# A change to a kernel

A Trainium2 kernel in Tile. Each change is traced through the code before it is run; then its result is given, and at the end why.

## The inputs

From the reference program:

~~~python
D_MODEL = 1024
BATCH = 1
SEQ = 512
DEPTH = 1
D_MIX = D_MODEL
D_A = D_MIX // 2
D_B = D_MIX - D_A
A_GROUPS = 8
A_GROUP_DIM = D_A // A_GROUPS
CHUNK = 128
B_HEADS = 8
HEAD_DIM = D_B // B_HEADS
DILATED_BRANCHES = ((128, 1), (512, 4), (2048, 16))
ROPE_THETA = 10000.0
D_IN = 2 * D_A + 3 * D_B
N_KEYS = 128
N_EXPERTS = N_KEYS * N_KEYS
PEER_HEADS = 8
PEER_TOPK = 16
D_KEY = 256
PEER_TOKEN_BLOCK = 128
EPS = 1e-6
kernel_name = "hybrid_gmlp_dilated_attn_peer_block"
_drawn_inputs = setup_inputs
def setup_inputs(seed: int = 0) -> dict:
    key = jax.random.key(seed)
    ks = jax.random.split(key, 17)
    f32 = jnp.float32
    n = lambda k, shape: jax.random.normal(k, shape, dtype=f32)
    return {
        "x": n(ks[0], (BATCH, SEQ, D_MODEL)),
        "norm1_g": 1.0 + 0.02 * n(ks[1], (DEPTH, D_MODEL)),
        "w_in": n(ks[2], (DEPTH, D_MODEL, D_IN)) * D_MODEL ** -0.5,
        "ln_v_g": 1.0 + 0.02 * n(ks[3], (DEPTH, D_A)),
        "ln_v_b": 0.02 * n(ks[4], (DEPTH, D_A)),
        "w_spatial": n(ks[5], (DEPTH, A_GROUPS, CHUNK, CHUNK)) * CHUNK ** -0.5,
        "b_spatial": 0.02 * n(ks[6], (DEPTH, A_GROUPS, CHUNK)),
        "out_norm_a_g": 1.0 + 0.02 * n(ks[7], (DEPTH, D_A)),
        "out_norm_b_g": 1.0 + 0.02 * n(ks[8], (DEPTH, D_B)),
        "w_out": n(ks[9], (DEPTH, D_MIX, D_MODEL)) * D_MIX ** -0.5,
        "norm2_g": 1.0 + 0.02 * n(ks[10], (DEPTH, D_MODEL)),
        "w_query": n(ks[11], (DEPTH, D_MODEL, PEER_HEADS * D_KEY)) * D_MODEL ** -0.5,
        "sub_keys": n(ks[12], (DEPTH, 2, N_KEYS, D_KEY // 2)) * (D_KEY // 2) ** -0.5,
        "expert_u": n(ks[13], (DEPTH, N_EXPERTS, D_MODEL)) * D_MODEL ** -0.5,
        "expert_v": n(ks[14], (DEPTH, N_EXPERTS, D_MODEL)) * PEER_HEADS ** -0.5,
        "final_norm_g": 1.0 + 0.02 * n(ks[15], (D_MODEL,)),
    }
def setup_inputs(seed=0):
    import zlib
    import numpy as np
    out = dict(_drawn_inputs(seed))
    spreads = {}
    factors = {'ln_v_g': 11.64,
     'ln_v_b': 11.308,
     'b_spatial': 10.383,
     'out_norm_a_g': 10.807,
     'out_norm_b_g': 11.117,
     'norm2_g': 10.246,
     'final_norm_g': 8.192}
    for name, (base, spread) in spreads.items():
        noise = np.random.default_rng([zlib.crc32(name.encode()), seed]).standard_normal(out[name].shape)
        drawn = base * np.exp(spread * noise) if base else spread * noise
        out[name] = __import__('jax').numpy.asarray(drawn.astype(out[name].dtype))
    for name, factor in factors.items():
        out[name] = (out[name] * factor).astype(out[name].dtype)
    return out
~~~

## The kernel

This version passes the check below.

~~~python
from contextlib import ExitStack
import concourse.bass as bass
import concourse.tile as tile
from concourse import mybir
from concourse.masks import make_identity
from concourse._compat import with_exitstack
F32 = mybir.dt.float32
F32R = mybir.dt.float32r
F16 = mybir.dt.float16
BF16 = mybir.dt.bfloat16
I32 = mybir.dt.int32
U32 = mybir.dt.uint32
AF = mybir.ActivationFunctionType
ALU = mybir.AluOpType
AX = mybir.AxisListType
PSUM = bass.MemoryType.PSUM
DRAM = bass.MemoryType.DRAM
NB = 4
DB = 3
DT = DB * 128
KT = 8
H = 8
HD = 64
TOPK = 16
NK = 128
EPS = 1e-6
NEG = -1.0e30
GRID = ((0, 1, 16), (1, 1, 8), (2, 2, 5), (4, 4, 3), (8, 8, 1))
NCAND = sum(n * m for _, n, m in GRID)
WTOK = 32
NWC = DT // WTOK
WG = 4
RING = 27
AHEAD = 22
GSCALE = 32768.0
UVB = 4
@with_exitstack
def peer_block(ctx: ExitStack, tc: tile.TileContext, A, out, dbg=None):
    nc = tc.nc
    V, S, G, T, Q = nc.vector, nc.scalar, nc.gpsimd, nc.tensor, nc.sync
    def dump(name, ap):
        if dbg is not None and name in dbg:
            Q.dma_start(dbg[name], ap)
    keep = ctx.enter_context(tc.tile_pool(name="keep", bufs=1))
    tpool = ctx.enter_context(tc.tile_pool(name="tpool", bufs=KT))
    upool = ctx.enter_context(tc.tile_pool(name="upool", bufs=2))
    pu = ctx.enter_context(tc.tile_pool(name="pu", bufs=2, space=PSUM))
    dram = ctx.enter_context(tc.tile_pool(name="dram", bufs=1, space=DRAM))
    ident = keep.tile([128, 128], F32, name="ident")
    make_identity(nc, ident)
    iota = keep.tile([128, 128], F32, name="iota")
    G.iota(iota, pattern=[[1, 128]], base=0, channel_multiplier=0, allow_small_or_imprecise_dtypes=True)
    eps = keep.tile([128, 1], F32, name="eps")
    G.memset(eps, EPS)
    xlast = keep.tile([128, 1024], F32, name="xlast")
    xd = dram.tile([DB, 128, 1024], F32, name="xd")
    wd = dram.tile([NWC, 128, NK, WTOK], F32, name="wd")
    def rstd_of(pool, src, n, scr):
        ss = pool.tile([128, 1], F32, name="ss", bufs=4)
        S.activation(scr, src, AF.Square, accum_out=ss)
        sd = pool.tile([128, 1], F32, name="sd", bufs=4)
        S.activation(sd, ss, AF.Sqrt, bias=eps, scale=1.0 / n)
        rs = pool.tile([128, 1], F32, name="rs", bufs=4)
        V.reciprocal(rs, sd)
        return rs
    def split(hi, lo, src, sub):
        S.copy(hi, src)
        sub.tensor_tensor(lo, src, hi.bitcast(F32), op=ALU.subtract)
    def to_T(psp, srcs, gain):
        res = []
        for k, blocks in enumerate(srcs):
            ps = psp.tile([128, 512], F32, name="tr", bufs=2)
            for b in range(NB):
                T.transpose(ps[:, b * 128:(b + 1) * 128], blocks[b], ident)
            hi = tpool.tile([128, 512], F32R, name="thi")
            lo = tpool.tile([128, 512], F32R, name="tlo")
            S.activation(hi, ps, AF.Copy, scale=gain[:, k:k + 1])
            V.scalar_tensor_tensor(lo, ps, gain[:, k:k + 1], hi.bitcast(F32), op0=ALU.mult, op1=ALU.subtract)
            res.append((hi, lo))
        return res
    pr_ctx = ExitStack()
    pr = pr_ctx.enter_context(tc.tile_pool(name="pr", bufs=1, space=PSUM))
    tr_ctx = ExitStack()
    tk = tr_ctx.enter_context(tc.tile_pool(name="tk", bufs=1))
    x1 = [tk.tile([128, 1024], F32, name=f"x1_{b}") for b in range(DB)] + [xlast]
    gains = tk.tile([128, 3, KT], F32, name="gains")
    Q.dma_start(gains, A["gains"])
    for b in range(NB):
        Q.dma_start(x1[b], A["x"][b * 128:(b + 1) * 128, :])
    rope = tk.tile([128, NB, 3, 32], F32, name="rope")
    Q.dma_start(rope, A["rope"])
    mask = tk.tile([128, NB, 512], F32, name="mask")
    xs = []
    for b in range(NB):
        t = tk.tile([128, 1024], F32, name="xs", bufs=4)
        rs = rstd_of(tk, x1[b], 1024, t)
        V.tensor_scalar(t, x1[b], rs, None, op0=ALU.mult)
        xs.append(t)
    hT = to_T(pr, [[xs[b][:, k * 128:(k + 1) * 128] for b in range(NB)] for k in range(KT)], gains[:, 0])
    def proj(lhs, w, n):
        ps = [pr.tile([128, 512], F32, name="acc", bufs=4) for _ in range(NB)]
        for k in range(KT):
            raw = tk.tile([128, 512], F32, name="wraw", bufs=3)
            Q.dma_start(raw, w[k * 128:(k + 1) * 128, n * 512:(n + 1) * 512])
            whi = tk.tile([128, 512], F32R, name="whi", bufs=3)
            wlo = tk.tile([128, 512], F32R, name="wlo", bufs=3)
            split(whi, wlo, raw, V)
            hi, lo = lhs[k]
            for b in range(NB):
                c = slice(b * 128, (b + 1) * 128)
                T.matmul(ps[b], hi[:, c], whi, start=(k == 0), stop=False)
                T.matmul(ps[b], hi[:, c], wlo, start=False, stop=False)
                T.matmul(ps[b], lo[:, c], whi, start=False, stop=(k == KT - 1))
        return ps
    qkT = {}
    for nm, n in (("q", 2), ("k", 3)):
        ps = proj(hT, A["w_in"], n)
        rot = []
        for b in range(NB):
            p4 = ps[b].rearrange("p (h s c) -> p h s c", h=H, s=2)
            t1 = tk.tile([128, H, 2, 32], F32, name="t1", tag="w1", bufs=2)
            t2 = tk.tile([128, H, 2, 32], F32, name="t2", tag="w2", bufs=2)
            V.tensor_tensor(t1, p4, rope[:, b, None, None, 0, :].to_broadcast([128, H, 2, 32]), op=ALU.mult)
            for s in range(2):
                V.tensor_tensor(t2[:, :, s, :], p4[:, :, 1 - s, :],
                                rope[:, b, None, 1 + s, :].to_broadcast([128, H, 32]), op=ALU.mult)
            r = tk.tile([128, 512], F32, name="rot", bufs=4)
            G.tensor_tensor(r, t1.rearrange("p h s c -> p (h s c)"), t2.rearrange("p h s c -> p (h s c)"), op=ALU.add)
            rot.append(r)
        qkT[nm] = []
        for j in range(4):
            pt = pr.tile([128, 512], F32, name="tr", bufs=2)
            for b in range(NB):
                T.transpose(pt[:, b * 128:(b + 1) * 128], rot[b][:, j * 128:(j + 1) * 128], ident)
            hi = tk.tile([128, 512], F32R, name=f"{nm}Th{j}")
            lo = tk.tile([128, 512], F32R, name=f"{nm}Tl{j}")
            split(hi, lo, pt, V)
            qkT[nm].append((hi, lo))
    ps = proj(hT, A["w_in"], 4)
    vs = []
    for b in range(NB):
        t = tk.tile([128, 512], F32, name=f"v{b}")
        S.copy(t, ps[b])
        vs.append(t)
    Q.dma_start(mask, A["mask"])
    lnp = tk.tile([128, 2, 512], F32, name="lnp", tag="g2")
    Q.dma_start(lnp, A["ln"].rearrange("(o a) n -> o a n", o=1).to_broadcast([128, 2, 512]))
    ps = proj(hT, A["w_in"], 1)
    va = []
    for b in range(NB):
        t = tk.tile([128, 512], F32, name="va", tag="rot", bufs=4)
        sm = tk.tile([128, 3], F32, name="lnsum", bufs=4)
        S.activation(t, ps[b], AF.Gelu_apprx_tanh, accum_out=sm[:, 0:1])
        V.tensor_scalar(sm[:, 1:2], sm[:, 0:1], -1.0 / 512, None, op0=ALU.mult)
        sq = tk.tile([128, 512], F32, name="scr", bufs=2)
        S.activation(sq, t, AF.Square, bias=sm[:, 1:2], accum_out=sm[:, 2:3])
        sd = tk.tile([128, 2], F32, name="lnsd", bufs=4)
        S.activation(sd[:, 0:1], sm[:, 2:3], AF.Sqrt, bias=eps, scale=1.0 / 512)
        V.reciprocal(sd[:, 1:2], sd[:, 0:1])
        V.tensor_scalar(t, t, sm[:, 1:2], sd[:, 1:2], op0=ALU.add, op1=ALU.mult)
        G.tensor_tensor(t, t, lnp[:, 0, :], op=ALU.mult)
        G.tensor_tensor(t, t, lnp[:, 1, :], op=ALU.add)
        va.append(t)
    ps = proj(hT, A["w_in"], 0)
    ua = tk.tile([128, NB, 512], F32, name="ua")
    for b in range(NB):
        S.activation(ua[:, b, :], ps[b], AF.Gelu_apprx_tanh)
    bo = []
    for i in range(NB):
        po = pr.tile([128, 512], F32, name="acc", bufs=4)
        l8 = tk.tile([128, 2, H], F32, name="l8", bufs=2)
        for h in range(H):
            rows = slice((h % 2) * 64, (h % 2) * 64 + 64)
            pss = pu.tile([128, 512], F32, name="pu")
            qh, ql = (t[rows, i * 128:(i + 1) * 128] for t in qkT["q"][h // 2])
            kh, kl = (t[rows, :] for t in qkT["k"][h // 2])
            T.matmul(pss, qh, kh, start=True, stop=False)
            T.matmul(pss, qh, kl, start=False, stop=False)
            T.matmul(pss, ql, kh, start=False, stop=True)
            sm = tk.tile([128, 512], F32, name="sm", tag="w1", bufs=2)
            mx = tk.tile([128, 2], F32, name="mx", bufs=4)
            V.tensor_tensor_reduce(sm, pss, mask[:, i, :], op0=ALU.add, op1=ALU.max, scale=HD ** -0.5,
                                   scalar=-3.0e38, accum_out=mx[:, 0:1])
            V.tensor_scalar(mx[:, 1:2], mx[:, 0:1], -1.0, None, op0=ALU.mult)
            S.activation(sm, sm, AF.Exp, bias=mx[:, 1:2], accum_out=l8[:, 0, h:h + 1])
            pt = pr.tile([128, 512], F32, name="tr", bufs=2)
            for j in range(NB):
                T.transpose(pt[:, j * 128:(j + 1) * 128], sm[:, j * 128:(j + 1) * 128], ident)
            st = tk.tile([128, 512], F32, name="st", tag="w2", bufs=2)
            S.copy(st, pt)
            for j in range(NB):
                T.matmul(po[:, h * HD:(h + 1) * HD], st[:, j * 128:(j + 1) * 128], vs[j][:, h * HD:(h + 1) * HD],
                         start=(j == 0), stop=(j == NB - 1))
        V.reciprocal(l8[:, 1, :], l8[:, 0, :])
        t = tk.tile([128, 512], F32, name="bo", tag="xs", bufs=4)
        V.tensor_tensor(t.rearrange("p (h c) -> p h c", h=H), po.rearrange("p (h c) -> p h c", h=H),
                        l8[:, 1, :, None].to_broadcast([128, H, HD]), op=ALU.mult)
        bo.append(t)
    wsp = tk.tile([128, 8, 128], F32, name="wsp")
    Q.dma_start(wsp, A["w_sp"])
    bsp = tk.tile([128, 8], F32, name="bsp")
    Q.dma_start(bsp, A["b_sp"])
    for g in range(8):
        pm = pr.tile([128, 512], F32, name="tr", bufs=2)
        for b in range(NB):
            T.matmul(pm[:, b * 64:(b + 1) * 64], wsp[:, g, :], va[b][:, g * 64:(g + 1) * 64], start=True, stop=True)
        us = ua[:, :, g * 64:(g + 1) * 64]
        V.scalar_tensor_tensor(us, pm[:, :256].rearrange("p (b c) -> p b c", b=NB), bsp[:, g:g + 1], us,
                               op0=ALU.add, op1=ALU.mult)
    sc = tk.tile([128, 512], F32, name="scr", bufs=2)
    for b in range(NB):
        for t in (ua[:, b, :], bo[b]):
            rs = rstd_of(tk, t, 512, sc)
            V.tensor_scalar(t, t, rs, None, op0=ALU.mult)
    mT = to_T(pr, [[ua[:, b, k * 128:(k + 1) * 128] for b in range(NB)] for k in range(4)]
              + [[bo[b][:, k * 128:(k + 1) * 128] for b in range(NB)] for k in range(4)], gains[:, 1])
    for n in range(2):
        ps = proj(mT, A["w_out"], n)
        for b in range(NB):
            c = slice(n * 512, (n + 1) * 512)
            V.tensor_tensor(x1[b][:, c], ps[b], x1[b][:, c], op=ALU.add)
    xs = []
    for b in range(NB):
        t = tk.tile([128, 1024], F32, name="xs", bufs=4)
        rs = rstd_of(tk, x1[b], 1024, t)
        V.tensor_scalar(t, x1[b], rs, None, op0=ALU.mult)
        xs.append(t)
    h2T = to_T(pr, [[xs[b][:, k * 128:(k + 1) * 128] for b in range(NB)] for k in range(KT)], gains[:, 2])
    g2 = tk.tile([128, 1024], F32, name="g2", tag="g2")
    Q.dma_start(g2, A["g2"].rearrange("(o n) -> o n", o=1).to_broadcast([128, 1024]))
    h2 = []
    for b in range(DB, NB):
        t = keep.tile([128, 1024], F32, name=f"h2_{b}")
        V.tensor_tensor(t, xs[b], g2, op=ALU.mult)
        h2.append(t)
        dump("h2", t)
    for b in range(DB):
        Q.dma_start(xd[b], x1[b])
    tr_ctx.close()
    ctx.enter_context(tc.manual_schedule())
    ring = ctx.enter_context(tc.tile_pool(name="ring", bufs=RING))
    gp = ctx.enter_context(tc.tile_pool(name="gp", bufs=1))
    rt_ctx = ExitStack()
    rt = rt_ctx.enter_context(tc.tile_pool(name="rt", bufs=1))
    iota_b = gp.tile([128, NK], BF16, name="iota_b")
    V.tensor_copy(iota_b, iota)
    NQ = 2 * H
    raws, parts = {}, {}
    def load(i):
        if i < NQ + NK:
            raws[i] = upool.tile([128, KT, 128], F32, name="uraw")
            Q.dma_start(raws[i], A["w_q"][i] if i < NQ else A["uT"][i - NQ])
    def part(i):
        if i < NQ + NK:
            hi = upool.tile([128, KT, 128], F32R, name="uhi")
            lo = upool.tile([128, KT, 128], F32R, name="ulo")
            split(hi, lo, raws.pop(i), G)
            parts[i] = (hi, lo)
    def product(i, n):
        hi, lo = parts.pop(i)
        ps = pu.tile([128, 512], F32, name="pu")
        o = ps[:, :n]
        for k in range(KT):
            T.matmul(o, hi[:, k, :], h2T[k][0][:, :n], start=(k == 0), stop=False)
            yield None
            T.matmul(o, hi[:, k, :], h2T[k][1][:, :n], start=False, stop=False)
            yield None
        for k in range(KT):
            T.matmul(o, lo[:, k, :], h2T[k][0][:, :n], start=False, stop=(k == KT - 1))
            yield o if k == KT - 1 else None
    load(0)
    load(1)
    part(0)
    keys = rt.tile([128, 2, NK], F32, name="keys")
    Q.dma_start(keys, A["keysT"])
    scg = gp.tile([128, H, 2, NK], F32, name="scg")
    dense = (rt.tile([128, H, DB, 2, TOPK], F32, name="s16"), rt.tile([128, H, DB, 2, TOPK], U32, name="i16"))
    late = (gp.tile([128, H, 1, 2, TOPK], F32, name="gs16"), gp.tile([128, H, 1, 2, TOPK], U32, name="gi16"))
    def top16(m, ix, s):
        V.max(m[:, 0:8], s)
        V.max_index(ix[:, 0:8], m[:, 0:8], s)
        V.match_replace(s, m[:, 0:8], s, NEG)
        V.max(m[:, 8:16], s)
        V.max_index(ix[:, 8:16], m[:, 8:16], s)
    thr, lens = [], []
    for a0, na, nb_ in GRID:
        for a in range(na):
            thr.append(sum(lens))
            lens.append(nb_)
    def candidates(pool, lists, h):
        s16 = lists[0]
        nb = s16.shape[2]
        cand = pool.tile([128, nb, NCAND], F32, name="cand", bufs=2)
        pos = 0
        for a0, na, nb_ in GRID:
            sh = [128, nb, na, nb_]
            V.tensor_tensor(cand[:, :, pos:pos + na * nb_].rearrange("p h (a b) -> p h a b", a=na),
                            s16[:, h, :, 0, a0:a0 + na, None].to_broadcast(sh),
                            s16[:, h, :, 1, None, 0:nb_].to_broadcast(sh), op=ALU.add)
            pos += na * nb_
        return cand
    def decode(pool, lists, ci, outs):
        _, nh, nb, _ = PK = list(ci.shape)
        n = nh * nb
        tl = lambda nm: pool.tile(PK, F32, name=nm)
        cf, ra, rb, mk = tl("cf"), tl("ra"), tl("rb"), tl("mk")
        V.tensor_copy(cf, ci)
        V.tensor_scalar(ra, cf, float(thr[8] - 1), 0.0, op0=ALU.subtract, op1=ALU.max)
        V.tensor_copy(rb, cf)
        for a in range(1, 8):
            V.scalar_tensor_tensor(ra, cf, thr[a] - 0.5, ra, op0=ALU.is_ge, op1=ALU.add)
            V.tensor_scalar(mk, cf, thr[a] - 0.5, float(thr[a] - thr[a - 1]), op0=ALU.is_ge, op1=ALU.mult)
            V.tensor_tensor(rb, rb, mk, op=ALU.subtract)
        V.scalar_tensor_tensor(rb, cf, thr[8] - 0.5, rb, op0=ALU.is_lt, op1=ALU.mult)
        fi = pool.tile([128, nh, nb, 2, TOPK], F32, name="fi")
        V.tensor_copy(fi, lists)
        yield
        io = iota[:, None, None, 0:TOPK].to_broadcast([128, n, TOPK, TOPK])
        ohs = []
        for r in (rb, ra):
            oh = pool.tile([128, nh, nb, TOPK, TOPK], BF16, name="oh", bufs=2)
            V.tensor_tensor(oh.rearrange("p h b r c -> p (h b) r c"),
                            r.rearrange("p h b k -> p (h b) k")[:, :, :, None].to_broadcast([128, n, TOPK, TOPK]),
                            io, op=ALU.is_equal)
            ohs.append(oh)
        for p, oh, eng in ((1, ohs[0], G), (0, ohs[1], V)):
            for h in range(nh):
                eng.tensor_tensor(oh[:, h], oh[:, h], fi[:, h, :, p, None, :].to_broadcast([128, nb, TOPK, TOPK]),
                                  op=ALU.mult)
        V.tensor_reduce(outs[0], ohs[1], axis=AX.X, op=ALU.add)
        yield
        V.tensor_reduce(outs[1], ohs[0], axis=AX.X, op=ALU.add)
        yield
    def softmax(pool, top, g):
        PK = list(top.shape)
        V.tensor_tensor(g, top, top[:, :, :, 0:1].to_broadcast(PK), op=ALU.subtract)
        yield
        S.activation(g, g, AF.Exp)
        yield
        sm = pool.tile([128, 2, PK[1], PK[2]], F32, name="gsum")
        V.tensor_reduce(sm[:, 0], g, axis=AX.X, op=ALU.add)
        V.reciprocal(sm[:, 1], sm[:, 0])
        V.tensor_tensor(g, g, sm[:, 1, :, :, None].to_broadcast(PK), op=ALU.mult)
        yield
    HG = (3, 3, 2)
    route = [rt.tile([128, DB, H, TOPK], F32, name=f"route{i}") for i in range(3)]
    by_head = [r.rearrange("p b h k -> p h b k") for r in route]
    top = rt.tile([128, H, DB, TOPK], F32, name="top")
    ci = rt.tile([128, H, DB, TOPK], U32, name="ci")
    qTs = {}
    def query(c):
        load(c + 2)
        part(c + 1)
        for o in product(c, 512):
            pass
        qTs[c] = rt.tile([128, 512], F32, name="qT", bufs=2)
        S.copy(qTs[c], o)
    def scores(c):
        h, p = divmod(c, 2)
        ps = pr.tile([128, 512], F32, name="tr", bufs=2)
        qT = qTs.pop(c)
        for b in range(NB):
            T.matmul(ps[:, b * 128:(b + 1) * 128], qT[:, b * 128:(b + 1) * 128], keys[:, p, :], start=True, stop=True)
        sc = rt.tile([128, DB, NK], F32, name="sc", bufs=3)
        S.copy(sc.rearrange("p b k -> p (b k)"), ps[:, :DT])
        S.copy(scg[:, h, p, :], ps[:, DT:])
        for b in range(DB):
            top16(dense[0][:, h, b, p, :], dense[1][:, h, b, p, :], sc[:, b, :])
    cands = {}
    steps = []
    def step():
        while steps:
            if next(steps[0], True) is None:
                return
            steps.pop(0)
    def pick_head(h):
        cand = cands.pop(h)
        for b in range(DB):
            top16(top[:, h, b, :], ci[:, h, b, :], cand[:, b, :])
        h0 = 0
        for n in HG:
            if h == h0 + n - 1:
                steps.append(decode(rt, dense[1][:, h0:h0 + n], ci[:, h0:h0 + n], [r[:, h0:h0 + n] for r in by_head]))
            h0 += n
    for c in range(NQ + 1):
        if c < NQ:
            query(c)
        step()
        if c >= 1:
            scores(c - 1)
            if (c - 1) % 2 == 1:
                cands[(c - 1) // 2] = candidates(rt, dense, (c - 1) // 2)
            elif c > 1:
                pick_head((c - 1) // 2 - 1)
    acts = {}
    prog = {"u": 0, "gen": None, "gelu": None}
    def flush():
        if prog["gelu"] is not None:
            e, o = prog["gelu"]
            acts[e] = ring.tile([128, DT], F32, name="act")
            S.activation(acts[e], o, AF.Gelu_apprx_tanh)
            prog["gelu"] = None
    def ahead(n, limit):
        while n > 0:
            if prog["gen"] is None:
                if prog["u"] >= min(limit, NK):
                    return
                i = prog["u"] + NQ
                load(i + 2)
                part(i + 1)
                prog["gen"] = product(i, DT)
            o = next(prog["gen"])
            n -= 1
            if o is not None:
                flush()
                prog["gelu"] = (prog["u"], o)
                prog["gen"] = None
                prog["u"] += 1
    while steps:
        step()
    pick_head(H - 1)
    gating = softmax(rt, top, by_head[2])
    FIRST = 72
    next(gating)
    for _ in range(3):
        ahead(FIRST // 3, AHEAD)
        next(gating, None)
        step()
        flush()
    tsc = {}
    def turn(b):
        rows = []
        for nm, t, scale in (("i1T", route[0], 1.0), ("i2T", route[1], 1.0), ("gT", route[2], GSCALE)):
            ps = pr.tile([128, 512], F32, name="tr", bufs=2)
            T.transpose(ps[:, :128], t[:, b].rearrange("p h k -> p (h k)"), ident)
            r = rt.tile([128, 128], F32, name=nm, bufs=2)
            S.activation(r, ps[:, :128], AF.Copy, scale=scale)
            rows.append(r)
        i1T, i2T, gT = rows
        n2 = rt.tile([128, 128], F32, name="n2", bufs=2)
        V.tensor_scalar(n2, i2T, -1.0, None, op0=ALU.mult)
        gw = rt.tile([128, 128, 2], F16, name="gw", bufs=2)
        V.tensor_copy(gw[:, :, 1], gT)
        V.tensor_tensor(gw[:, :, 0], gT, gw[:, :, 1], op=ALU.subtract)
        tsc[b] = (i1T, i2T, n2, gw.rearrange("p t s -> p (t s)").bitcast(F32))
    turn(0)
    NACT, NPOOL = 2, 3
    def hots(t8):
        b, t0 = divmod(t8 * 8, 128)
        i1T, i2T, n2, gw = tsc[b]
        a = rt.tile([128, 8, NK], F32, name="oha", tag="oh", bufs=2)
        c = rt.tile([128, 8, NK], BF16, name="ohb", bufs=2)
        d = rt.tile([128, NACT, NK], BF16, name="ohd", bufs=2)
        for j in range(NACT):
            S.activation(d[:, j, :], iota_b, AF.Abs, bias=n2[:, t0 + j:t0 + j + 1])
        S.activation(c[:, 0:NACT, :], d, AF.Relu, bias=1.0, scale=-1.0)
        for j in range(NACT, 8):
            eng = G if j < NACT + NPOOL else V
            eng.tensor_scalar(c[:, j, :], iota_b, i2T[:, t0 + j:t0 + j + 1], None, op0=ALU.is_equal)
        for j in range(8):
            V.tensor_scalar(a[:, j, :], iota, i1T[:, t0 + j:t0 + j + 1], gw[:, t0 + j:t0 + j + 1],
                            op0=ALU.is_equal, op1=ALU.mult)
        return a.rearrange("p t k -> p (t k)").bitcast(F16).rearrange("p (t k s) -> p t k s", t=8, s=2), c
    N8 = DT // 8
    per = WTOK // 8
    wst = None
    hot = hots(0)
    evac = []
    def put():
        for ps, dst in evac:
            S.activation(dst, ps.rearrange("p t k -> p k t"), AF.Copy, scale=1.0 / GSCALE)
        evac.clear()
    for t8 in range(N8):
        a, c = hot
        if t8 % per == 0:
            wst = rt.tile([128, NK, WTOK], F32, name="wst", bufs=2)
        new = []
        for q in range(2):
            pw = pr.tile([128, 4, NK], F32, name="acc", bufs=4)
            for j in range(4):
                for s in (1, 0):
                    T.matmul(pw[:, j, :], c[:, 4 * q + j, :], a[:, 4 * q + j, :, s], start=(s == 1), stop=(s == 0))
            t0 = (t8 % per) * 8 + 4 * q
            new.append((pw, wst[:, :, t0:t0 + 4]))
            ahead((AHEAD * 24 - FIRST) // (2 * N8) + 1, AHEAD)
        if t8 + 1 < N8:
            hot = hots(t8 + 1)
        if t8 % 16 == 8 and t8 // 16 + 1 < DB:
            turn(t8 // 16 + 1)
        evac.extend(new)
        put()
        flush()
        if t8 % per == per - 1:
            Q.dma_start(wd[t8 // per], wst)
    ahead(10 ** 6, AHEAD)
    rt_ctx.close()
    pr_ctx.close()
    ex = ctx.enter_context(tc.tile_pool(name="ex", bufs=2))
    pa = ctx.enter_context(tc.tile_pool(name="pa", bufs=1, space=PSUM))
    acc = [[pa.tile([128, 512], F32, name=f"acc{b}{n}") for n in range(2)] for b in range(DB)]
    gb = NB - 1
    groute = [gp.tile([128, H, 1, TOPK], F32, name=f"groute{i}") for i in range(3)]
    ei = gp.tile([128, 128], I32, name="ei")
    def gather_routing():
        for h in range(H):
            for p in range(2):
                top16(late[0][:, h, 0, p, :], late[1][:, h, 0, p, :], scg[:, h, p, :])
            yield
        gtop = gp.tile([128, H, 1, TOPK], F32, name="gtop")
        gci = gp.tile([128, H, 1, TOPK], U32, name="gci")
        for h in range(H):
            cand = candidates(gp, late, h)
            top16(gtop[:, h, 0, :], gci[:, h, 0, :], cand[:, 0, :])
            if h % 2:
                yield
        gating = softmax(gp, gtop, groute[2])
        for h in range(0, H, 2):
            next(gating, None)
            yield from decode(gp, late[1][:, h:h + 2], gci[:, h:h + 2], [r[:, h:h + 2] for r in groute])
        fl = lambda t: t.rearrange("p h b k -> p (h b k)")
        V.scalar_tensor_tensor(fl(groute[0]), fl(groute[0]), float(NK), fl(groute[1]), op0=ALU.mult, op1=ALU.add)
        V.tensor_copy(ei, fl(groute[0]))
    gg = groute[2].rearrange("p h b k -> p (h b k)")
    uvs, dots = {}, {}
    def gather(r):
        uvs[r] = ex.tile([128, 2, 1024], F32, name="uv", bufs=UVB)
        G.indirect_dma_start(out=uvs[r].rearrange("p s d -> p (s d)"), out_offset=None, in_=A["uv"],
                             in_offset=bass.IndirectOffsetOnAxis(ap=ei[:, r:r + 1], axis=0))
    def gather_dot(r):
        uv = uvs[r]
        d = dots[r] = ex.tile([128, 2], F32, name="dot", bufs=4)
        V.scalar_tensor_tensor(uv[:, 0, :], uv[:, 0, :], 1.0, h2[0], op0=ALU.mult, op1=ALU.mult, accum_out=d[:, 0:1])
        S.activation(d[:, 1:2], d[:, 0:1], AF.Gelu_apprx_tanh)
    def gather_add(r):
        uv, d = uvs.pop(r), dots.pop(r)
        V.tensor_tensor(d[:, 1:2], d[:, 1:2], gg[:, r:r + 1], op=ALU.mult)
        V.scalar_tensor_tensor(xlast, uv[:, 1, :], d[:, 1:2], xlast, op0=ALU.mult, op1=ALU.add)
    wts, vraws, vparts, was = {}, {}, {}, {}
    def vload(e):
        if e < NK:
            if e % WG == 0:
                wts[e // WG] = ex.tile([128, NWC, WG, WTOK], F32, name="wt")
                Q.dma_start(wts[e // WG], wd[:, :, e:e + WG, :].rearrange("c p e t -> p c e t"))
            vraws[e] = ex.tile([128, 1024], F32, name="vraw")
            Q.dma_start(vraws[e], A["uv"][e * 128:(e + 1) * 128, 1024:2048])
    def vsplit(e, eng):
        if e < NK:
            hi = ex.tile([128, 1024], F32R, name="vhi")
            lo = ex.tile([128, 1024], F32R, name="vlo")
            split(hi, lo, vraws.pop(e), eng)
            vparts[e] = (hi, lo)
    wmuls = {}
    def wmul(e):
        if e < NK:
            wa = wmuls[e] = ex.tile([128, DT], F32, name="wa")
            V.tensor_tensor(wa.rearrange("p (c t) -> p c t", c=NWC),
                            acts.pop(e).rearrange("p (c t) -> p c t", c=NWC), wts[e // WG][:, :, e % WG, :], op=ALU.mult)
    def wsplit(e):
        if e < NK:
            hi = ex.tile([128, DT], F32R, name="wahi")
            lo = ex.tile([128, DT], F32R, name="walo")
            split(hi, lo, wmuls.pop(e), V)
            was[e] = (hi, lo)
    def vproduct(e, b):
        (whi, wlo), (vhi, vlo) = was[e], vparts[e]
        c = slice(b * 128, (b + 1) * 128)
        for i, (l, r) in enumerate(((whi, vhi), (whi, vlo), (wlo, vhi))):
            for n in range(2):
                T.matmul(acc[b][n], l[:, c], r[:, n * 512:(n + 1) * 512], start=(e == 0 and i == 0),
                         stop=(e == NK - 1 and i == 2))
    vload(0)
    vload(1)
    vsplit(0, V)
    ahead(24 * 4, AHEAD + 4)
    flush()
    wmul(0)
    wsplit(0)
    routing = gather_routing()
    issued, dotted, added = 0, 0, 0
    quota = 0.0
    def step_adds(n):
        nonlocal issued, dotted, added
        for _ in range(n):
            if added < dotted:
                gather_add(added)
                added += 1
                if issued < 128:
                    gather(issued)
                    issued += 1
    for e in range(NK):
        tail = prog["u"] >= NK
        vload(e + 2)
        wmul(e + 1)
        ahead(24, NK)
        if routing is not None:
            for _ in range(2):
                if next(routing, True):
                    routing = None
                    break
            if routing is None:
                while issued < UVB:
                    gather(issued)
                    issued += 1
                rate = 128.0 / ((NK - 2 - e) - 0.5 * RING)
        elif dotted < 128:
            quota += rate * (0.5 if tail else 1.0)
        n = min(int(quota), 128 - dotted)
        quota -= n
        todo = dotted - added
        vsplit(e + 1, G if tail else V)
        step_adds(todo)
        wsplit(e + 1)
        for i in range(n):
            gather_dot(dotted)
            dotted += 1
            if i + 1 < n:
                step_adds(1)
        if e == NK - 2:
            while added < 128:
                if dotted < 128:
                    gather_dot(dotted)
                    dotted += 1
                step_adds(1)
        flush()
        if e < NK - 2:
            for b in range(DB):
                vproduct(e, b)
        elif e == NK - 1:
            fg = ex.tile([128, 1024], F32, name="fg", tag="uv", bufs=UVB)
            xback = [ex.tile([128, 1024], F32, name="xback", tag="uv", bufs=UVB) for b in range(DB)]
            for b in range(DB):
                Q.dma_start(xback[b], xd[b])
            Q.dma_start(fg, A["gf"].rearrange("(o n) -> o n", o=1).to_broadcast([128, 1024]))
            def finish(b):
                x = xlast if b == gb else xback[b]
                if b < DB:
                    for n in range(2):
                        c = slice(n * 512, (n + 1) * 512)
                        V.tensor_tensor(x[:, c], acc[b][n], x[:, c], op=ALU.add)
                t = ex.tile([128, 1024], F32, name="fin", tag="vraw")
                rs = rstd_of(ex, x, 1024, t)
                V.scalar_tensor_tensor(t, x, rs, fg, op0=ALU.mult, op1=ALU.mult)
                Q.dma_start(out[b * 128:(b + 1) * 128, :], t)
            finish(gb)
            for b in range(DB):
                vproduct(e - 1, b)
                vproduct(e, b)
                finish(b)
def arrays_of(x, norm1_g, w_in, ln_v_g, ln_v_b, w_spatial, b_spatial, out_norm_a_g, out_norm_b_g,
              w_out, norm2_g, w_query, sub_keys, expert_u, expert_v, final_norm_g):
    import numpy as np
    c = lambda a: np.ascontiguousarray(np.asarray(a))
    per_part = lambda a: c(np.asarray(a).reshape(KT, 128).T)
    pos = np.arange(512, dtype=np.float32)
    inv = (1.0 / (np.float32(10000.0) ** (np.arange(0, HD, 2, dtype=np.float32) / np.float32(HD)))).astype(np.float32)
    ang = pos[:, None] * inv[None, :]
    rope = np.stack([np.cos(ang), -np.sin(ang), np.sin(ang)], axis=1).astype(np.float32)
    i = np.arange(512)
    rel = np.abs(i[:, None] - i[None, :])
    cnt = np.zeros((512, 512), np.float64)
    for window, dil in ((128, 1), (512, 4), (2048, 16)):
        cnt += (rel % dil == 0) & (rel <= (window // (2 * dil)) * dil)
    mask = np.where(cnt > 0, np.log(np.maximum(cnt, 1)) * HD ** 0.5, NEG).astype(np.float32)
    blocks = lambda a: c(a.reshape(NB, 128, *a.shape[1:]).swapaxes(0, 1))
    return {
        "x": c(x[0]),
        "gains": c(np.stack([per_part(norm1_g[0]),
                             per_part(np.concatenate([np.asarray(out_norm_a_g[0]), np.asarray(out_norm_b_g[0])])),
                             per_part(norm2_g[0])], axis=1)),
        "rope": blocks(rope), "mask": blocks(mask),
        "w_in": c(w_in[0]), "w_out": c(w_out[0]),
        "ln": c(np.stack([np.asarray(ln_v_g[0]), np.asarray(ln_v_b[0])])),
        "w_sp": c(np.asarray(w_spatial[0]).transpose(2, 0, 1)), "b_sp": c(np.asarray(b_spatial[0]).T),
        "w_q": c(np.asarray(w_query[0]).reshape(KT, 128, 16, 128).transpose(2, 1, 0, 3)),
        "keysT": c(np.asarray(sub_keys[0]).transpose(2, 0, 1)),
        "g2": c(norm2_g[0]), "gf": c(final_norm_g),
        "uT": c(np.asarray(expert_u[0]).reshape(NK, 128, KT, 128).transpose(0, 3, 2, 1)),
        "uv": c(np.concatenate([np.asarray(expert_u[0]), np.asarray(expert_v[0])], axis=1)),
    }
def kernel(**inputs):
    import numpy as np
    import concourse.bacc as bacc
    from concourse.bass_utils import run_bass_kernel_spmd
    arrays = arrays_of(**inputs)
    nc = bacc.Bacc("TRN2", target_bir_lowering=False, num_devices=1)
    A = {n: nc.dram_tensor(f"in_{n}_dram", a.shape, mybir.dt.from_np(a.dtype), kind="ExternalInput").ap()
         for n, a in arrays.items()}
    out = nc.dram_tensor("out_0_dram", (512, 1024), F32, kind="ExternalOutput").ap()
    with tile.TileContext(nc) as tc:
        peer_block(tc, A, out)
    r = run_bass_kernel_spmd(nc, [{f"in_{n}_dram": a for n, a in arrays.items()}], core_ids=[0])
    return r.results[0]["out_0_dram"].reshape(1, 512, 1024)
~~~

## The check

Each version is built for the chip and then run in the instruction-level simulator with its race detector on. The run must end, and the outputs must be finite and agree with the reference within bounds. A version can fail by a data race, a semaphore race, a deadlock, NaN or inf, wrong values, a read of memory that it has not written, or a refusal by the build. The simulator fills memory that was never written with NaN and refuses most reads of bytes that still belong to an earlier tile. Tile gives a tile its slot at its first write; tiles of one tag take their slots in the order in which the code first writes them, while other ready work may be reordered; a deadlock over slots is found when the kernel is built. The race detector takes semaphore waits and drains, with what follows from them, as order. Queue order serves between TensorE's matmuls and transposes, except in the row-tile case below; on another engine it does not order a compute instruction's write after an earlier compute instruction's read, whatever the distance. It also counts as data races, when nothing orders them, two engines on one PSUM bank and 32-partition quadrant, reads included; two matmuls from different row tiles of one tiling mode into one bank and quadrant; and two Pool instructions in which different Q7 cores both read or both write the same 16 partitions, the cores being counted from each operand's start partition. A wait on an engine's compute instruction covers its earlier compute instructions. Most reads of SBUF or PSUM bytes last written under another tensor's name are refused, padding included.

## Change 1, to the kernel above

~~~diff
--- before.py
+++ after.py
@@ -31,7 +31,7 @@
 NWC = DT // WTOK
 WG = 4
 RING = 27
-AHEAD = 22
+AHEAD = 23
 GSCALE = 32768.0
 UVB = 4
 @with_exitstack
@@ -302,35 +302,38 @@
     def decode(pool, lists, ci, outs):
         _, nh, nb, _ = PK = list(ci.shape)
         n = nh * nb
-        tl = lambda nm: pool.tile(PK, F32, name=nm)
-        cf, ra, rb, mk = tl("cf"), tl("ra"), tl("rb"), tl("mk")
+        tl = lambda nm, dt: pool.tile(PK, dt, name=nm)
+        cf, at, mk = tl("cf", F16), tl("at", F16), tl("mk", F16)
         V.tensor_copy(cf, ci)
-        V.tensor_scalar(ra, cf, float(thr[8] - 1), 0.0, op0=ALU.subtract, op1=ALU.max)
-        V.tensor_copy(rb, cf)
+        V.tensor_scalar(mk, cf, 63.0, 61.0 - 63.0 * thr[8], op0=ALU.mult, op1=ALU.add)
+        V.scalar_tensor_tensor(at, mk, 0.0, cf, op0=ALU.max, op1=ALU.add)
         for a in range(1, 8):
-            V.scalar_tensor_tensor(ra, cf, thr[a] - 0.5, ra, op0=ALU.is_ge, op1=ALU.add)
-            V.tensor_scalar(mk, cf, thr[a] - 0.5, float(thr[a] - thr[a - 1]), op0=ALU.is_ge, op1=ALU.mult)
-            V.tensor_tensor(rb, rb, mk, op=ALU.subtract)
-        V.scalar_tensor_tensor(rb, cf, thr[8] - 0.5, rb, op0=ALU.is_lt, op1=ALU.mult)
-        fi = pool.tile([128, nh, nb, 2, TOPK], F32, name="fi")
+            V.tensor_scalar(mk, cf, thr[a] - 0.5, 64.0 - (thr[a] - thr[a - 1]), op0=ALU.is_ge, op1=ALU.mult)
+            V.tensor_tensor(at, at, mk, op=ALU.add)
+        ai, rw, cl = tl("ai", I32), tl("rw", I32), tl("cl", I32)
+        V.tensor_copy(ai, at)
+        V.tensor_scalar(rw, ai, 6, None, op0=ALU.arith_shift_right)
+        V.tensor_scalar(cl, ai, 63, None, op0=ALU.bitwise_and)
+        fi = pool.tile([128, nh, nb, 2, TOPK], BF16, name="fi")
         V.tensor_copy(fi, lists)
         yield
-        io = iota[:, None, None, 0:TOPK].to_broadcast([128, n, TOPK, TOPK])
+        wide = [128, n, TOPK, TOPK]
         ohs = []
-        for r in (rb, ra):
+        for r in (rw, cl):
             oh = pool.tile([128, nh, nb, TOPK, TOPK], BF16, name="oh", bufs=2)
-            V.tensor_tensor(oh.rearrange("p h b r c -> p (h b) r c"),
-                            r.rearrange("p h b k -> p (h b) k")[:, :, :, None].to_broadcast([128, n, TOPK, TOPK]),
-                            io, op=ALU.is_equal)
+            S.copy(oh.rearrange("p h b r c -> p (h b) r c"),
+                   r.rearrange("p h b k -> p (h b) k")[:, :, :, None].to_broadcast(wide))
             ohs.append(oh)
-        for p, oh, eng in ((1, ohs[0], G), (0, ohs[1], V)):
-            for h in range(nh):
-                eng.tensor_tensor(oh[:, h], oh[:, h], fi[:, h, :, p, None, :].to_broadcast([128, nb, TOPK, TOPK]),
-                                  op=ALU.mult)
-        V.tensor_reduce(outs[0], ohs[1], axis=AX.X, op=ALU.add)
         yield
-        V.tensor_reduce(outs[1], ohs[0], axis=AX.X, op=ALU.add)
-        yield
+        for p, oh in enumerate(ohs):
+            o4 = oh.rearrange("p h b r c -> p (h b) r c")
+            V.tensor_tensor(o4, o4, iota_b[:, None, None, 0:TOPK].to_broadcast(wide), op=ALU.is_equal)
+            V.tensor_tensor(o4, o4, fi.rearrange("p h b s k -> p (h b) s k")[:, :, p, None, :].to_broadcast(wide),
+                            op=ALU.mult)
+            for w in (8, 4, 2):
+                V.tensor_tensor(o4[:, :, :, 0:w], o4[:, :, :, 0:w], o4[:, :, :, w:2 * w], op=ALU.add)
+            V.tensor_tensor(outs[p], oh[:, :, :, :, 0], oh[:, :, :, :, 1], op=ALU.add)
+            yield
     def softmax(pool, top, g):
         PK = list(top.shape)
         V.tensor_tensor(g, top, top[:, :, :, 0:1].to_broadcast(PK), op=ALU.subtract)
@@ -422,8 +425,8 @@
     gating = softmax(rt, top, by_head[2])
     FIRST = 72
     next(gating)
-    for _ in range(3):
-        ahead(FIRST // 3, AHEAD)
+    for _ in range(4):
+        ahead(FIRST // 4, AHEAD)
         next(gating, None)
         step()
         flush()
@@ -444,18 +447,18 @@
         V.tensor_tensor(gw[:, :, 0], gT, gw[:, :, 1], op=ALU.subtract)
         tsc[b] = (i1T, i2T, n2, gw.rearrange("p t s -> p (t s)").bitcast(F32))
     turn(0)
-    NACT, NPOOL = 2, 3
+    NACT = 2
     def hots(t8):
         b, t0 = divmod(t8 * 8, 128)
         i1T, i2T, n2, gw = tsc[b]
-        a = rt.tile([128, 8, NK], F32, name="oha", tag="oh", bufs=2)
-        c = rt.tile([128, 8, NK], BF16, name="ohb", bufs=2)
-        d = rt.tile([128, NACT, NK], BF16, name="ohd", bufs=2)
+        a = rt.tile([128, 8, NK], F32, name="oha", bufs=3)
+        c = rt.tile([128, 8, NK], BF16, name="ohb", bufs=3)
+        d = rt.tile([128, NACT, NK], BF16, name="ohd", bufs=3)
         for j in range(NACT):
             S.activation(d[:, j, :], iota_b, AF.Abs, bias=n2[:, t0 + j:t0 + j + 1])
         S.activation(c[:, 0:NACT, :], d, AF.Relu, bias=1.0, scale=-1.0)
         for j in range(NACT, 8):
-            eng = G if j < NACT + NPOOL else V
+            eng = G if j < NACT + 2 + t8 % 2 else V
             eng.tensor_scalar(c[:, j, :], iota_b, i2T[:, t0 + j:t0 + j + 1], None, op0=ALU.is_equal)
         for j in range(8):
             V.tensor_scalar(a[:, j, :], iota, i1T[:, t0 + j:t0 + j + 1], gw[:, t0 + j:t0 + j + 1],
@@ -464,14 +467,14 @@
     N8 = DT // 8
     per = WTOK // 8
     wst = None
-    hot = hots(0)
+    hot = [hots(0), hots(1)]
     evac = []
     def put():
         for ps, dst in evac:
             S.activation(dst, ps.rearrange("p t k -> p k t"), AF.Copy, scale=1.0 / GSCALE)
         evac.clear()
     for t8 in range(N8):
-        a, c = hot
+        a, c = hot.pop(0)
         if t8 % per == 0:
             wst = rt.tile([128, NK, WTOK], F32, name="wst", bufs=2)
         new = []
@@ -483,8 +486,8 @@
             t0 = (t8 % per) * 8 + 4 * q
             new.append((pw, wst[:, :, t0:t0 + 4]))
             ahead((AHEAD * 24 - FIRST) // (2 * N8) + 1, AHEAD)
-        if t8 + 1 < N8:
-            hot = hots(t8 + 1)
+        if t8 + 2 < N8:
+            hot.append(hots(t8 + 2))
         if t8 % 16 == 8 and t8 // 16 + 1 < DB:
             turn(t8 // 16 + 1)
         evac.extend(new)
@@ -514,9 +517,10 @@
             if h % 2:
                 yield
         gating = softmax(gp, gtop, groute[2])
-        for h in range(0, H, 2):
+        for h in range(0, H, 4):
             next(gating, None)
-            yield from decode(gp, late[1][:, h:h + 2], gci[:, h:h + 2], [r[:, h:h + 2] for r in groute])
+            next(gating, None)
+            yield from decode(gp, late[1][:, h:h + 4], gci[:, h:h + 4], [r[:, h:h + 4] for r in groute])
         fl = lambda t: t.rearrange("p h b k -> p (h b k)")
         V.scalar_tensor_tensor(fl(groute[0]), fl(groute[0]), float(NK), fl(groute[1]), op0=ALU.mult, op1=ALU.add)
         V.tensor_copy(ei, fl(groute[0]))
~~~

### Trace

1. Hunks in order.
 - `AHEAD` goes from 22 to 23, which moves the `acts` ring count and the limits of `ahead`.
 - `decode` gets fp16 `cf`/`at`/`mk`, int32 `ai`/`rw`/`cl` and a bf16 `fi`. ScalarE copies broadcast indices into `oh`, VectorE compares, multiplies and folds, and there are four yields instead of three.
 - The gating loop runs four trips of `FIRST // 4`.
 - `hots` drops `tag="oh"` from `oha`, gives `oha`/`ohb`/`ohd` three buffers each, and alternates two or three Pool columns.
 - `hot` becomes a list holding two entries ahead.
 - `gather_routing` decodes four heads at a time, with two `next(gating, None)` per pass.

2. Ring: does `AHEAD + 4` overrun `RING = 27`? `ahead(24 * 4, AHEAD + 4)` ends at u = 27, and `flush()` writes acts 0..26, which is 27 slots exactly. Act 27 is written by the flush at e = 0. Its slot is that of act 0, whose last reader `wmul(0)` was issued before the loop. At a middle trip, e = 50, act 77 takes act 50's slot, read by `wmul(50)` at e = 49. The last, act 127, comes at e = 100. No cycle follows.

3. Decode arithmetic. The row lengths are 16, 8, 5, 5, 3, 3, 3, 3, then eight of 1, so thr[1..8] = 16, 24, 29, 34, 37, 40, 43, 46. All seven terms `64.0 - (thr[a] - thr[a - 1])` sum to 448 - 43 = 405.
 - cf = 0 gives at = 0, and cf = 16 gives 16 + 48 = 64, so row 1, column 0.
 - cf = 45 has mk = 63·45 + 61 - 2898 = -2, clamped to 0; 45 + 405 = 450, row 7, column 2.
 - cf = 46 has mk = 61; 46 + 61 + 405 = 512, row 8.
 - cf = 53 has mk = 502; 960, row 15.

 Values kept after the clamp are integers at or below 960, exact in fp16. The rounded negatives are thrown away by `op0=ALU.max`. The shift by 6 and the mask 63 act on nonnegative int32. The values hold.

4. Output pairing. `for r in (rw, cl)` makes `ohs[0]` the row one-hot, multiplied by `fi` list p = 0 into `outs[0]`. The old `outs[0]` also came from `ra` with p = 0. Indices up to 127 are exact in bf16, and the fold adds at most one nonzero value. Each fold adds w..2w to 0..w in place, and the range w..2w is disjoint from the one it writes. `iota_b` is written by `V.tensor_copy(iota_b, iota)` before any decode.

5. Generators. Rows of heads 0–2 are queued at c = 7 and take their yields at c = 8..11; heads 3–5 are queued at c = 13 and drained by `while steps`. Heads 6–7 need four yields, and four trips give four `step()` calls, with all writes before the last yield. The FIRST quota is 4·18 = 72. In `gather_routing`, four `next(gating, None)` calls cover the three softmax pieces. Routing yields are 8 + 4 + 2·4 = 20, so it ends at e = 10 and rate = 128/102.5 = 1.25; n is at most 2 and the four uv slots suffice.

6. `hots` slots. Before the loop, trips 0 and 1 hold two slots. At t8 = 0 the third goes to `hots(2)`. At t8 = 1, `hots(3)` needs slot 0, whose matmuls were issued at t8 = 0. `hots(16)` is issued at t8 = 14, after `turn(1)` at t8 = 8; `hots(32)` is issued at t8 = 30, after `turn(2)` at t8 = 24. The last is `hots(47)` at t8 = 45. Order and slots are consistent.

7. Space is the remaining question, because `oha` no longer shares with `oh`. Bytes per partition with `rt` open:
 - keep: ident 512, iota 512, eps 32, xlast 4096, h2_3 4096 = 9248.
 - tpool: 16 × 2048 = 32768. upool: 6 × 4096 = 24576. ring: 27 × 1536 = 41472.
 - rt before `hots`: keys 1024, s16 + i16 6144, cand 1296, fp16 temporaries 864, int32 temporaries 1728, fi 576, oh 2 × 4608 = 9216, gsum 192, route 4608, top + ci 3072, qT 4096, sc 4608, i1T/i2T/gT 3072, n2 1024, gw 1024 = 42544.
 - rt from there: oha 3 × 4096 = 12288, ohb 3 × 2048 = 6144, ohd 3 × 512 = 1536, wst 2 × 16384 = 32768. rt total 95280.
 - gp: iota_b 256, scg 8192, gs16 + gi16 2048, groute 1536, ei 512, gtop + gci 1024, cand 432, temporaries 384 + 768, fi 256, oh 2 × 2048 = 4096, gsum 64 = 19568.

 The sum is 9248 + 32768 + 24576 + 41472 + 95280 + 19568 = 222912 bytes.

8. Against the limit: the Trainium skill's SBUF page gives 224 KiB active less 16 KiB of DMA-descriptor scratch, 208 KiB = 212992 bytes. The excess is 9920 bytes. The old code under the same sum: rt has oh/oha shared 9216, ohb 4096, ohd 1024 and the fp32 decode tiles 3456, giving 80720; gp is 16880; the total is 205664, which fits, as a passing kernel must.

9. Could the total shrink if `gp` takes space only for tags already asked for? At that point `gp` has been asked for `iota_b`, `scg`, `gs16` and `gi16`, 10496 bytes. The total becomes 213840, still 848 over. `tpool` is read by `product`, the ring is a single tag of 27, and `wst` is two live buffers, so none of those drop out. `rt` closes only after the weight loop. The added `oha` (12288), `ohb` (+2048) and `ohd` (+512) are what pass the limit.

10. The later phase: ex has uv 32768, dot 128, wt 12288, vraw/vhi/vlo 24576, wa/wahi/walo 9216 and ss/sd/rs 384 = 79360. With the other pools this makes 206992, which fits. The overflow is confined to the `rt` phase.

11. Weighing: arithmetic, generators, ring and slot order all close. The one fault found is the SBUF total while `rt` is open, 222912 bytes against 212992, which does not depend on any schedule and is met before anything runs. The uncertainty is how the builder totals pools and the exact bytes it leaves usable. The forecast is that the build refuses the kernel for lack of space.

Verdict before the run: the build refuses it (chance of passing: 14 in 100).

### Result

The version was refused by the build.

~~~text
ValueError: Not enough space for pool "rt" with 93.09375 kb per partition, max_allocated=0 in MemoryType.SB. There was 83.1875 kb per partition left
  Pool allocated at kernel.py:244
  line 694, in kernel: peer_block(tc, A, out)
~~~

## Trying a fix

Steps 7 and 8 found this. The message's 93.09375 kb for `rt` is 95328 bytes against step 7's 95280, and its 83.1875 kb left is 85184. The shortfall of 10144 bytes needs `oha` back in `oh`'s slots, plus `gp`'s late decode scratch moved to `ex`.

~~~diff
--- before.py
+++ after.py
@@ -321,5 +321,5 @@
         ohs = []
         for r in (rw, cl):
-            oh = pool.tile([128, nh, nb, TOPK, TOPK], BF16, name="oh", bufs=2)
+            oh = pool.tile([128, nh, nb, TOPK, TOPK], BF16, name="oh", bufs=3)
             S.copy(oh.rearrange("p h b r c -> p (h b) r c"),
                    r.rearrange("p h b k -> p (h b) k")[:, :, :, None].to_broadcast(wide))
@@ -452,5 +452,5 @@
         b, t0 = divmod(t8 * 8, 128)
         i1T, i2T, n2, gw = tsc[b]
-        a = rt.tile([128, 8, NK], F32, name="oha", bufs=3)
+        a = rt.tile([128, 8, NK], F32, name="oha", tag="oh", bufs=3)
         c = rt.tile([128, 8, NK], BF16, name="ohb", bufs=3)
         d = rt.tile([128, NACT, NK], BF16, name="ohd", bufs=3)
@@ -521,5 +521,5 @@
             next(gating, None)
             next(gating, None)
-            yield from decode(gp, late[1][:, h:h + 4], gci[:, h:h + 4], [r[:, h:h + 4] for r in groute])
+            yield from decode(ex, late[1][:, h:h + 4], gci[:, h:h + 4], [r[:, h:h + 4] for r in groute])
         fl = lambda t: t.rearrange("p h b k -> p (h b k)")
         V.scalar_tensor_tensor(fl(groute[0]), fl(groute[0]), float(NK), fl(groute[1]), op0=ALU.mult, op1=ALU.add)
~~~

Three shared slots of 4608 cut `rt` by 7680 to 87648 bytes. Moving 5504 bytes out of `gp` raises the room to 90688. `ex` gains 8960 bytes, leaving about 2368 in the last phase. All dense decode work precedes `hots(0)`, and three slots still serve two entries ahead. The remaining risk is an unseen fault in the integer decode or the new order, which the refusal hid; that weighs more than space. Chance of passing: 83 in 100.

The patched version passed the check.

The patch cures the fault by freeing real bytes: the build places the pools and the check passes; the patched version was not run on a chip. The `oha` and `ex` hunks were not tested apart. "needs" is too strong: beside the shared tag, and with `gp`'s `oh` kept at two slots, `ohb` in `qT`'s tag, three slots of 2048, would save 4096 against the 2464 still short. What it gives up is `oha` slots free of earlier `oh` uses.

## Why change 1 failed

The rule comes from the message and from Tile: tiles of one tag share slots of the largest size, different tags add up, and a pool must fit what the pools opened before it leave.

Before the change, the shared `oh` tag kept `oha` from adding to `rt`, and decoding two heads at a time kept the scratch in `gp` smaller.

On a chip. The build refuses this version, so no program exists and nothing reaches a chip.

The trace in hindsight. The forecast before the first run was right, by the right cause. Steps 7 and 8 decided it.

Step 7 is false at "cand 1296": NCAND is 54, so 648 bytes pad to 672 and two make 1344. That is the whole gap between "rt total 95280" and the message's figure. In `gp`, "cand 432" should be 448. Step 8's "The excess is 9920 bytes" should be 10144: the padding explains 64, and 160 more are unavailable outside `rt` for a reason that no printed line shows. The same padding makes the other sums too small: 222912 should be 222976, the old total 205664 should be 205728, step 9's 213840 should be 213888 (896 over, not 848), and step 10's 206992 should be 207008, each before those 160 bytes. No conclusion changes.

Step 9's doubt, a `gp` counted only in part, is settled: the space left matches the whole of `gp` to within those 160 bytes. The arithmetic, generators and lookahead of steps 3 to 6, which the refusal kept from running, ran in the patched version and passed the check.

To carry over. When a tile loses a shared tag, gains a buffer or grows, or a new tag is added, add up its pool again in bytes, each tile padded to 32, together with every pool open at that moment, before looking at order or values.
